# A change to a kernel

A Trainium2 kernel in Tile. Each change is traced through the code before it is run; then its result is given, and at the end why.

## The inputs

From the reference program:

~~~python
D_MODEL = 2048
BATCH = 1
SEQ = 256
DEPTH = 1
MIX_WIDTH = D_MODEL
ATTN_WIDTH = MIX_WIDTH // 2
CONV_WIDTH = MIX_WIDTH - ATTN_WIDTH
HEAD_DIM = 128
N_HEADS = ATTN_WIDTH // HEAD_DIM
CONV_GROUP = 128
N_CONV_GROUPS = CONV_WIDTH // CONV_GROUP
CONV_K = 3
IN_WIDTH = 3 * ATTN_WIDTH + 3 * CONV_WIDTH
MOBA_BLOCK = 256
MOBA_TOPK = 3
Q_CHUNK = 32
D_FF = 5632
FFN_CONV_K = 3
EPS = 1e-6
NEG_INF = -1e30
kernel_name = "hybrid_moba_shortconv_convffn_block"
_drawn_inputs = setup_inputs
def setup_inputs(seed: int = 0) -> dict:
    key = jax.random.key(seed)
    ks = jax.random.split(key, 20)
    f32 = jnp.float32
    nrm = lambda k, shape, s: jax.random.normal(k, shape, f32) * s
    gain = lambda k, shape: 1.0 + 0.02 * jax.random.normal(k, shape, f32)
    return {
        "x": jax.random.normal(ks[0], (BATCH, SEQ, D_MODEL), f32),
        "c": jax.random.normal(ks[1], (BATCH, D_MODEL), f32),
        "w_ada": nrm(ks[2], (DEPTH, D_MODEL, 6 * D_MODEL), 0.5 * D_MODEL ** -0.5),
        "b_ada": nrm(ks[3], (DEPTH, 6 * D_MODEL), 0.02),
        "norm1_g": gain(ks[4], (DEPTH, D_MODEL)),
        "w_in": nrm(ks[5], (DEPTH, D_MODEL, IN_WIDTH), D_MODEL ** -0.5),
        "q_norm_g": gain(ks[6], (DEPTH, HEAD_DIM)),
        "k_norm_g": gain(ks[7], (DEPTH, HEAD_DIM)),
        "conv_w": nrm(ks[8], (DEPTH, CONV_K, CONV_WIDTH), CONV_K ** -0.5),
        "conv_b": nrm(ks[9], (DEPTH, CONV_WIDTH), 0.02),
        "attn_out_g": gain(ks[10], (DEPTH, ATTN_WIDTH)),
        "conv_out_g": gain(ks[11], (DEPTH, CONV_WIDTH)),
        "w_out": nrm(ks[12], (DEPTH, MIX_WIDTH, D_MODEL), MIX_WIDTH ** -0.5),
        "norm2_g": gain(ks[13], (DEPTH, D_MODEL)),
        "w_ffn_up": nrm(ks[14], (DEPTH, D_MODEL, 2 * D_FF), D_MODEL ** -0.5),
        "ffn_conv_w": nrm(ks[15], (DEPTH, FFN_CONV_K, 2 * D_FF), FFN_CONV_K ** -0.5),
        "ffn_conv_b": nrm(ks[16], (DEPTH, 2 * D_FF), 0.02),
        "w_ffn_down": nrm(ks[17], (DEPTH, D_FF, D_MODEL), D_FF ** -0.5),
    }
def setup_inputs(seed=0):
    import zlib
    import numpy as np
    out = dict(_drawn_inputs(seed))
    spreads = {}
    factors = {'norm1_g': 7.366,
     'q_norm_g': 8.0,
     'k_norm_g': 8.0,
     'conv_b': 8.0,
     'attn_out_g': 8.0,
     'conv_out_g': 8.0,
     'norm2_g': 8.0,
     'ffn_conv_b': 8.0}
    for name, (base, spread) in spreads.items():
        noise = np.random.default_rng([zlib.crc32(name.encode()), seed]).standard_normal(out[name].shape)
        drawn = base * np.exp(spread * noise) if base else spread * noise
        out[name] = __import__('jax').numpy.asarray(drawn.astype(out[name].dtype))
    for name, factor in factors.items():
        out[name] = (out[name] * factor).astype(out[name].dtype)
    return out
~~~

## The kernel

This version passes the check below.

~~~python
from contextlib import ExitStack
import concourse.bass as bass
import concourse.tile as tile
from concourse import mybir
from concourse.masks import make_identity
from concourse._compat import with_exitstack
F32 = mybir.dt.float32
F32R = mybir.dt.float32r
AF = mybir.ActivationFunctionType
ALU = mybir.AluOpType
AX = mybir.AxisListType
P = 128
D = 2048
S = 256
NK = D // P
ATT = 1024
HD = 128
NH = 8
DFF = 5632
EPS = 1e-6
SCALE = HD ** -0.5
NEG = -1e30
SH1, SC1, G1, SH2, SC2, G2 = range(6)
CFG = {'ada': [[3, 12, 512, False, 51, 12], [3, 0, 512, True, 58, 2], [2, 0, 1024, False, 24, 17],
         [0, 4, 512, True, 5, 6], [2, 8, 1024, False, 28, 20], [1, 8, 1024, False, 7, 15], [4, 4, 512, True, 38, 9],
         [5, 0, 1024, False, 86, 25], [4, 8, 512, False, 46, 13], [0, 2, 256, False, 0, 7], [1, 2, 256, True, 0, 6],
         [4, 0, 512, True, 49, 1], [1, 4, 512, False, 2, 6], [0, 8, 512, True, 11, 8], [3, 4, 512, True, 36, 8],
         [0, 12, 512, False, 15, 9], [4, 12, 512, False, 60, 10], [5, 8, 1024, False, 107, 10]],
 'bufs': [43, 10, 5, 3, 2],
 'turns': [['k', 0, 2], ['c', 0, 2], ['g', 0, 2], ['x', 0, 2], ['v', 0, 2], ['q', 0, 2], ['v', 2, 4], ['x', 2, 4],
           ['k', 2, 4], ['q', 2, 4], ['c', 2, 4], ['g', 2, 4], ['g0', 4, 8], ['x0', 4, 8], ['k0', 4, 8],
           ['v1', 4, 8], ['x1', 4, 8], ['g1', 4, 8], ['q1', 4, 8], ['c1', 4, 8], ['q0', 4, 8], ['v0', 4, 8],
           ['k1', 4, 8], ['c0', 4, 8], ['k0', 8, 16], ['q0', 8, 16], ['q1', 8, 16], ['v0', 8, 16], ['k1', 8, 16],
           ['c0', 8, 16], ['v1', 8, 16], ['x0', 8, 16], ['g0', 8, 16], ['c1', 8, 16], ['x1', 8, 16],
           ['g1', 8, 16]],
 'fill': [[3, 8]],
 'fill_at': [0, 3, 1],
 'tr3': 1,
 'split': [4, 8],
 'segs': [8, 5, 5, 4],
 'heads': [1, 4, 4, 2, 0, 4, 3, 0],
 'head_steps': [1, 1, 2, 3, 4],
 'conv': [[1, 2, 2, 5, 4, 6, 7, 8], [2, 3, 3, 3, 2, 3, 2, 6]],
 'qk': [[2, 6], [0, 7]],
 'norms': [50, 55],
 'x1': 54,
 'fcols': 3,
 'hold': [3, 2, 0],
 'evac': [4, 0, 0],
 'sq': [4, 6, 0],
 'tr': [5, 6, 1],
 'part': 0,
 'up': [[1, 3], [1, 3], [0, 0], [2, 2]],
 'gate': [-21, -14, -2, -11],
 'cls': {'add': 2,
         'h2_rest': 0,
         'att_n': 1,
         'qk_norm': 0,
         'out_norm': 0,
         'cols': -1,
         'conv_q': 1,
         'att_q': 0,
         'up_gate': 2,
         'hold_a': 0,
         'spread': 2,
         'conv_m': 2,
         'ffn_cols': 2,
         'h_chunks': -1,
         'evac_a': -1,
         'evac_down': 1,
         'conv_p': -1,
         'up_conv': 2,
         'att_p': 2,
         'ss_part': 2,
         'up_sum': 0,
         'sq_out': 1,
         'att_s': -1,
         'tr_out': 1,
         'evac': 1,
         'qk_stat': 0,
         'load_x': 0,
         'att_t': 1,
         'att_o': 2,
         'gate_down': 2,
         'conv_g': 0,
         'conv_c': 2,
         'evac_in': 0,
         'qk_root': 0,
         'evac_out': 1},
 'la': 2,
 'h_act': True,
 'h_lag': 1,
 'hi_late': [2, 3, 4, 5, 6, 7, 8, 10, 12, 15, 18, 19, 27, 31, 42, 44, 49, 50, 52, 53, 54, 56, 57, 63, 67, 70, 71,
             75, 76, 78, 80, 82, 86, 89, 90, 92, 93, 95, 96, 98, 100, 107, 108, 109, 110, 113, 115, 117, 118, 119,
             120, 123, 126, 128, 129, 130, 133, 135, 136, 137, 138, 140, 143, 146, 147, 148, 154, 155, 158, 159,
             162, 164, 166, 167, 171, 172, 174, 175, 176, 177, 178, 179, 180, 182, 184, 185, 189, 190, 194, 196]}
@with_exitstack
def tile_block(
    ctx: ExitStack,
    tc: tile.TileContext,
    x, c, w_ada, b_ada, norm1_g, w_in, q_norm_g, k_norm_g, conv_w, conv_b,
    attn_out_g, conv_out_g, w_out, norm2_g, w_up, fcw, fcb, w_down, out,
):
    nc = tc.nc
    mm = nc.tensor.matmul
    act = nc.scalar.activation
    V = nc.vector
    const = ctx.enter_context(tc.tile_pool(name="const", bufs=1))
    sb = ctx.enter_context(tc.tile_pool(name="sb", bufs=1))
    ps = ctx.enter_context(tc.tile_pool(name="ps", bufs=1, space=bass.MemoryType.PSUM))
    ctx.enter_context(tc.manual_schedule())
    def bank(name):
        return ps.tile([P, 512], F32, tag="b", bufs=8, name=name)
    def t2k(name, dt=F32):
        return sb.tile([P, 512], dt, tag="t2k", bufs=N_T2K, name=name)
    def t1k(name, dt=F32):
        return sb.tile([P, 256], dt, tag="t1k", bufs=N_T1K, name=name)
    def small(n, name):
        return sb.tile([P, n], F32, tag="small", bufs=16, name=name, padded_shape=[P, 32])
    def t4k(name):
        return sb.tile([P, 1024], F32, tag="t4k", bufs=N_T4K, name=name)
    N_T2K, N_T1K, N_RAW, N_HL, N_T4K = CFG["bufs"]
    def rows(name, srcs):
        n = sum(r for _, r in srcs)
        t = const.tile([n, P], F32, name=name)
        at = 0
        for src, r in srcs:
            nc.scalar.dma_start(t[at:at + r, :], src)
            at += r
        return t, n
    def by_p(v):
        return v.rearrange("(r p) -> r p", p=P)
    vc, _ = rows("vc", [(by_p(c[0]), 16)])
    vb, nb = rows("vb", [(by_p(norm1_g[0]), 16), (by_p(b_ada[0]), 96)])
    ident = const.tile([P, P], F32, name="ident")
    make_identity(nc, ident)
    ones = const.tile([P, P], F32, name="ones")
    nc.vector.memset(ones, 1.0)
    c32 = const.tile([P, P], F32, name="c32")
    nc.vector.memset(c32, 1.0 / 32.0)
    mask = const.tile([P, 384], F32, name="mask")
    nc.gpsimd.memset(mask, 0.0)
    for a in (0, 256):
        nc.gpsimd.affine_select(out=mask[:, a:a + 128], in_=mask[:, a:a + 128],
                                compare_op=ALU.is_ge, fill=NEG, base=0,
                                pattern=[[-1, 128]], channel_multiplier=1)
    def to_cols(v, n, name):
        p = bank("pv_" + name)
        nc.tensor.transpose(p[:, :n], v[:n, :], ident[:n, :n])
        t = const.tile([P, n], F32, name=name)
        V.tensor_copy(t, p[:, :n])
        return t
    def rsqrt_a(ss, n, scale):
        m, t = small(n, "rsm"), small(n, "rst")
        V.tensor_scalar(m, ss, scale, EPS, op0=ALU.mult, op1=ALU.add)
        act(t, m, AF.Sqrt)
        return m, t
    def rsqrt_b(r, m, t):
        V.reciprocal(out=r, in_=t)
        V.scalar_tensor_tensor(out=t, in0=r, scalar=-0.5, in1=r, op0=ALU.mult, op1=ALU.mult)
        V.tensor_tensor(out=t, in0=t, in1=m, op=ALU.mult)
        V.scalar_tensor_tensor(out=r, in0=t, scalar=1.5, in1=r, op0=ALU.add, op1=ALU.mult)
    def rsqrt(r, ss, n, scale):
        rsqrt_b(r, *rsqrt_a(ss, n, scale))
    pending, ready = [], []
    def want(issue):
        pending.append(issue)
    def load_next():
        if pending:
            t = sb.tile([P, 4, 512], F32, tag="raw", bufs=N_RAW, name="raw")
            pending.pop(0)(t)
            ready.append(t)
    def take():
        t = ready.pop(0)
        return t
    def w_load(w, k0, nk, cols):
        def issue(t):
            if len(cols) == 1:
                a, n = cols[0]
                nc.sync.dma_start(
                    t[:, :nk, :n], w[0, k0 * P:(k0 + nk) * P, a:a + n].rearrange("(k p) f -> p k f", p=P))
            else:
                at = 0
                for a, n in cols:
                    nc.sync.dma_start(
                        t[:, :nk, at:at + n],
                        w[0, k0 * P:(k0 + nk) * P, a:a + n].rearrange("(k p) f -> p k f", p=P))
                    at += n
        return issue
    splits, halfway = [], []
    def split_hi(nk):
        t = take()
        hi = sb.tile([P, 4, 512], F32R, tag="hi", bufs=N_HL, name="hi")
        act(hi[:, :nk], t[:, :nk], AF.Copy)
        halfway.append((t, hi, nk))
    def split_lo():
        t, hi, nk = halfway.pop(0)
        lo = sb.tile([P, 4, 512], F32R, tag="lo", bufs=N_HL, name="lo")
        V.tensor_tensor(out=lo[:, :nk], in0=t[:, :nk], in1=hi[:, :nk].bitcast(F32), op=ALU.subtract)
        splits.append((hi, lo))
        load_next()
    csil = const.tile([P, NK], F32, name="csil")
    crep = const.tile([P, NK, 32], F32, name="crep")
    A1 = const.tile([P, NK], F32, name="A1")
    B1 = const.tile([P, NK], F32, name="B1")
    A2 = const.tile([P, NK], F32, name="A2")
    B2 = const.tile([P, NK], F32, name="B2")
    class Ada:
        def __init__(self, part, c0, n, pe):
            self.part, self.c0, self.n, self.pe = part, c0, n, pe
            self.rows = 2048 // n
            self.tiles = NK // self.rows
            self.nch = n // P
            self.acc = None
        def want(self, r):
            a = self.part * D + self.c0 * P
            k0 = r * self.rows
            def issue(t):
                nc.sync.dma_start(self.view(t), w_ada[0, k0 * P:(k0 + self.rows) * P, a:a + self.n]
                                  .rearrange("(k p) f -> p k f", p=P))
            return issue
        def view(self, t):
            return t.rearrange("p a b -> p (a b)").rearrange("p (k f) -> p k f", f=self.n)
        def consume(self, r):
            t = self.view(take())
            if r == self.tiles - 1 and self.gate():
                a = self.part * D + self.c0 * P
                self.bias = []
                for i in range(0, self.n, 512):
                    b = t2k(f"gb{self.part}_{self.c0}")
                    nc.sync.dma_start(b[0:1, :], b_ada[0:1, a + i:a + i + 512])
                    self.bias.append(b)
            if r == 0:
                what = f"ada{self.part}_{self.c0}"
                self.acc = (bank(what) if self.pe else t4k(what) if self.n > 512 else t2k(what))[:, :self.n]
            for j in range(self.rows):
                i = self.rows * r + j
                if self.pe:
                    q = 32 * (j % 4)
                    mm(self.acc[q:q + 32, :], crep[:, i, :], t[:, j, :],
                       start=(r == 0 and j < 4), stop=(r == self.tiles - 1 and j >= self.rows - 4),
                       tile_position=(0, q))
                elif i == 0:
                    V.tensor_scalar(self.acc, t[:, j, :], csil[:, i:i + 1], None, op0=ALU.mult)
                else:
                    V.scalar_tensor_tensor(out=self.acc, in0=t[:, j, :], scalar=csil[:, i:i + 1],
                                           in1=self.acc, op0=ALU.mult, op1=ALU.add)
            load_next()
        def gate(self):
            return self.part in (G1, G2)
        def evac(self):
            if self.pe:
                ev = t2k(f"adae{self.part}_{self.c0}")[:, :self.n]
                act(ev, self.acc, AF.Copy)
                self.acc = ev
            if self.gate():
                for i, b in enumerate(self.bias):
                    a = self.acc[0:1, i * 512:(i + 1) * 512]
                    V.scalar_tensor_tensor(out=a, in0=b[0:1, :], scalar=32.0 if self.pe else 1.0, in1=a,
                                           op0=ALU.mult, op1=ALU.add)
        def cols(self):
            m = self.nch
            z = small(8, "adaz")[:, :m]
            for h in range(0, m, 4):
                n = min(4, m - h)
                p = bank(f"adac{self.part}_{self.c0}")
                for k in range(n):
                    nc.tensor.transpose(p[:, k * P:(k + 1) * P], self.acc[:, (h + k) * P:(h + k + 1) * P], ident)
                if self.pe:
                    V.tensor_reduce(out=z[:, h:h + n],
                                    in_=p[:, :n * P].rearrange("p (k j r) -> p k j r", j=4, r=32)[:, :, :, 0],
                                    axis=AX.X, op=ALU.add)
                else:
                    for k in range(n):
                        act(self.acc[:, (h + k) * P:(h + k + 1) * P], p[:, k * P:(k + 1) * P], AF.Copy,
                            accum_out=z[:, h + k:h + k + 1])
            done.update((self.part, self.c0 + k) for k in range(m))
            b = bcol[:, self.part * NK + self.c0:self.part * NK + self.c0 + m]
            s = slice(self.c0, self.c0 + m)
            if self.part in (SH1, SH2):
                V.tensor_tensor(out=(B1 if self.part == SH1 else B2)[:, s], in0=z, in1=b, op=ALU.add)
            else:
                A, g = (A1, g1n) if self.part == SC1 else (A2, gain["n2"])
                V.scalar_tensor_tensor(out=z, in0=z, scalar=1.0, in1=b, op0=ALU.add, op1=ALU.add)
                V.tensor_tensor(out=A[:, s], in0=z, in1=g[:, s], op=ALU.mult)
        def spread(self):
            for i in range(0, self.n, 512):
                p = bank(f"adab{self.part}_{self.c0}")
                a = self.acc[:, i:i + 512]
                mm(p, c32 if self.pe else ones, a, start=True, stop=True)
                act(a, p, AF.Copy)
                gB[self.part, self.c0 // 4 + i // 512] = a
    gB = {}
    slots, tasks, extra = [], {}, {}
    def at(i, f, *a):
        tasks.setdefault(i, []).append((CFG["cls"].get(f.__name__, 0), f, a))
    done = set()
    now = [0]
    hT = {}
    pacc = {}
    mainp = {}
    QK = ["q0", "k0", "v0", "q1", "k1", "v1"]
    CV = ["c0", "x0", "g0", "c1", "x1", "g1"]
    COL = {"q0": 0, "q1": 1, "k0": 2, "k1": 3, "v0": 4, "v1": 5, "g0": 6, "g1": 7, "c0": 8, "c1": 9,
           "x0": 10, "x1": 11}
    def halves(v):
        return v[:, :256], v[:, 256:]
    def mm_tok(key, hi, lo, kts, nk, first, last, by_t=False):
        if first:
            mainp[key] = [bank(f"m{key}{t}") for t in range(2)]
        order = [(k, t) for t in range(2) for k in range(nk)] if by_t else [(k, t) for k in range(nk) for t in range(2)]
        for k, t in order:
            o = mainp[key][t]
            a, b = (v[:, t * P:(t + 1) * P] for v in kts[k])
            mm(o, a, hi[:, k], start=(first and k == 0), stop=False)
            mm(o, a, lo[:, k], start=False, stop=False)
            mm(o, b, hi[:, k], start=False, stop=(last and k == nk - 1))
    def evac_in(f):
        if in_last.get(f) == now[0]:
            done.add(f)
        for t in range(2):
            p = mainp[f][t]
            if (f, t) not in pacc:
                pacc[f, t] = t2k(f"pa_{f}{t}")
                act(pacc[f, t], p, AF.Copy)
            else:
                V.tensor_tensor(out=pacc[f, t], in0=p, in1=pacc[f, t], op=ALU.add)
    in_last = {}
    def pair_load(k, f):
        def issue(t):
            nc.sync.dma_start(t.rearrange("p (k h) f -> p k (h f)", k=2),
                              w_in[0, k * P:(k + 2) * P, COL[f] * 512:COL[f] * 512 + 1024]
                              .rearrange("(k p) f -> p k f", p=P))
        return issue
    turns, upto = [], {}
    for f, ka, kb in CFG["turns"]:
        fs, step = ((f,), 4) if f in COL else ((f + "0", f + "1"), 2)
        for g in fs:
            assert upto.get(g, 0) == ka
            upto[g] = kb
        turns += [(fs, k) for k in range(ka, kb, step)]
    assert len(upto) == 12 and set(upto.values()) == {16}
    uses = {}
    for i, (fs, _) in enumerate(turns):
        for f in fs:
            uses.setdefault(f, []).append(i)
    for i, (fs, k) in enumerate(turns):
        def near(f, d):
            u = uses[f]
            n = u.index(i) + d
            return 0 <= n < len(u) and abs(u[n] - i) <= 2
        def go(hi, lo, fs=fs, k=k, new=[not near(f, -1) for f in fs], end=[not near(f, 1) for f in fs]):
            m = 4 // len(fs)
            for h, f in enumerate(fs):
                mm_tok(f, hi[:, h::len(fs)], lo[:, h::len(fs)], [halves(hT[k + j]) for j in range(m)], m, new[h], end[h])
        slots.append((pair_load(k, fs[0]) if len(fs) == 2 else w_load(w_in, k, 4, [(COL[fs[0]] * 512, 512)]), 4, go))
        for f in fs:
            if not near(f, 1):
                at(len(slots), evac_in, f)
            if i == uses[f][-1]:
                in_last[f] = len(slots)
    N_IN = len(slots)
    mixT = {}
    x1, x1T = {}, {}
    ss2 = const.tile([P, 4, 2], F32, name="ss2")
    rAC = {}
    def load_x():
        for t in range(2):
            for f in range(4):
                x1[t, f] = t2k(f"x1_{t}{f}")
                nc.sync.dma_start(x1[t, f], x[0, t * P:(t + 1) * P, f * 512:(f + 1) * 512])
    def evac_a(f):
        done.add("ea")
        for t in range(2):
            y = t2k(f"y{f}{t}")
            V.scalar_tensor_tensor(out=y, in0=mainp["A", f][t], scalar=rAC["A"][:, t:t + 1], in1=gB[G1, f],
                                   op0=ALU.mult, op1=ALU.mult)
            V.tensor_tensor(out=x1[t, f], in0=y, in1=x1[t, f], op=ALU.add)
    def evac_c(f):
        assert "ea" in done and "part" in done
        done.add(f"ev{f}")
        for t in range(2):
            y = t2k(f"z{f}{t}")
            V.scalar_tensor_tensor(out=y, in0=mainp["C", f][t], scalar=rAC["C"][:, t:t + 1], in1=gB[G1, f],
                                   op0=ALU.mult, op1=ALU.mult)
            V.tensor_tensor(out=x1[t, f], in0=y, in1=x1[t, f], op=ALU.add)
    ya = {}
    def hold_a(f):
        assert ("A", f) in done
        for t in range(2):
            ya[t, f] = t2k(f"y{f}{t}")
            act(ya[t, f], mainp["A", f][t], AF.Copy, scale=rAC["A"][:, t:t + 1])
    def evac_out(f):
        assert ("C", f) in done
        done.add(f"ev{f}")
        for t in range(2):
            y = ya[t, f]
            V.scalar_tensor_tensor(out=y, in0=mainp["C", f][t], scalar=rAC["C"][:, t:t + 1], in1=y,
                                   op0=ALU.mult, op1=ALU.add)
            V.tensor_tensor(out=y, in0=y, in1=gB[G1, f], op=ALU.mult)
            V.tensor_tensor(out=x1[t, f], in0=y, in1=x1[t, f], op=ALU.add)
    def sq_out(f):
        assert f"ev{f}" in done
        done.add(f"sq{f}")
        for t in range(2):
            act(t2k("x1s"), x1[t, f], AF.Square, accum_out=ss2[:, f, t:t + 1])
    def tr_out(f):
        assert f"ev{f}" in done
        done.add(f"tr{f}")
        for h in range(2):
            p = bank(f"x1t{f}{h}")
            for k in range(2):
                for t in range(2):
                    nc.tensor.transpose(p[:, k * 256 + t * P:k * 256 + (t + 1) * P],
                                        x1[t, f][:, (2 * h + k) * P:(2 * h + k + 1) * P], ident)
            x1T[f * 2 + h] = t2k(f"x1T{f}{h}")
            act(x1T[f * 2 + h], p, AF.Copy)
    def ss_part():
        assert {"sq0", "sq1", "sq2"} <= done
        done.add("part")
        V.tensor_reduce(out=ss2[:, 3], in_=ss2[:, :3].rearrange("p f t -> p t f"), axis=AX.X, op=ALU.add)
        V.tensor_scalar(ss2[:, 3], ss2[:, 3], 1.0 / D, EPS, op0=ALU.mult, op1=ALU.add)
        act(small(2, "pre"), ss2[:, 3], AF.Sqrt)
    seq = [(g, part, k) for part, k0 in (("A", 0), ("C", 8)) for k in (k0, k0 + 4) for g in (0, 1)]
    seq += [(g, part, k) for g in (2, 3) for part, k0 in (("A", 0), ("C", 8)) for k in (k0, k0 + 4)]
    for n, (f, part, k) in enumerate(seq):
        def go(hi, lo, part=part, f=f, k=k, tf=n == len(seq) - 1):
            mm_tok((part, f), hi, lo, [halves(mixT[k + j]) for j in range(4)], 4, k % 8 == 0, k % 8 == 4, tf)
            if k % 8 == 4:
                done.add((part, f))
        slots.append((w_load(w_out, k, 4, [(f * 512, 512)]), 4, go))
        i = len(slots)
        if f < 3 and k == 4:
            at(i + CFG["hold"][f], hold_a, f)
        elif f < 3 and k == 12:
            at(i + CFG["evac"][f], evac_out, f)
            at(i + CFG["sq"][f], sq_out, f)
            at(i + CFG["tr"][f], tr_out, f)
        elif f == 3 and k == 4:
            at(i, evac_a, f)
            at(i + CFG["part"], ss_part)
    N_OUT = len(slots)
    h2T, gT, zp = {}, {}, {}
    def norm2():
        assert {"tr0", "tr1", "ev3"} <= done
        m, q, r = small(2, "n2m"), small(2, "n2q"), small(2, "n2r")
        for g, i in fill_a:
            g.consume(i)
        for t in range(2):
            act(t2k("x1s"), x1[t, 3], AF.Square, accum_out=q[:, t:t + 1])
        V.scalar_tensor_tensor(out=m, in0=q, scalar=1.0 / D, in1=ss2[:, 3], op0=ALU.mult, op1=ALU.add)
        act(q, m, AF.Sqrt)
        rsqrt_b(r, m, q)
        d = t1k("n2d")
        for t in range(2):
            V.tensor_scalar(d[:, t * P:(t + 1) * P], ident, r[:, t:t + 1], None, op0=ALU.mult)
        p = bank("n2b")
        mm(p[:, :256], ones, d, start=True, stop=True)
        for g, i in fill_b:
            g.consume(i)
        rB.append(t1k("rB"))
        act(rB[0], p[:, :256], AF.Copy)
        h2_chunks(range(cut[0]), p[:, :256])
    rB = []
    def h2_rest(ks):
        h2_chunks(ks, rB[0])
    def h2_chunks(ks, rB):
        assert all((part, c) in done for part in (SC2, SH2) for c in ks)
        ts = {}
        for n in range(len(ks) + 1):
            if n < len(ks):
                k = ks[n]
                xt = x1T[k // 2][:, (k % 2) * 256:(k % 2) * 256 + 256]
                t = ts[k] = t1k("h2f")
                V.scalar_tensor_tensor(out=t, in0=xt, scalar=A2[:, k:k + 1], in1=rB, op0=ALU.mult, op1=ALU.mult)
                h2T[k] = t2k(f"h2_{k}", F32R)
                act(h2T[k][:, :256], t, AF.Identity, bias=B2[:, k:k + 1])
            if n:
                k = ks[n - 1]
                V.scalar_tensor_tensor(out=h2T[k][:, 256:], in0=ts[k], scalar=B2[:, k:k + 1],
                                       in1=h2T[k][:, :256].bitcast(F32), op0=ALU.add, op1=ALU.subtract)
    at(N_OUT, evac_c, 3)
    at(N_OUT + CFG["tr3"], tr_out, 3)
    at(N_OUT, norm2)
    ub, uy = {}, {}
    def up_sum(grp):
        new = grp not in ub
        c = [t2k(f"ub{grp}") for _ in range(2)]
        for ft in range(4):
            act(c[ft // 2][:, (ft % 2) * 256:(ft % 2) * 256 + 256], zp[grp][ft][:, 256:], AF.Copy)
        for ft in range(4):
            d = c[ft // 2][:, (ft % 2) * 256:(ft % 2) * 256 + 256]
            V.tensor_tensor(out=d, in0=zp[grp][ft][:, :256], in1=d, op=ALU.add)
        if new:
            ub[grp] = c
        else:
            for a, b in zip(ub[grp], c):
                V.tensor_tensor(out=a, in0=a, in1=b, op=ALU.add)
        del zp[grp]
    def up_conv(grp):
        uy[grp] = [t2k(f"uy{grp}") for _ in range(2)]
        for w in range(2):
            for j in range(2):
                i = w * 44 + 2 * grp + j
                b, y = (v[w][:, j * 256:(j + 1) * 256] for v in (ub[grp], uy[grp]))
                act(y, b, AF.Identity, bias=fcols[3][:, i:i + 1], scale=fcols[2][:, i:i + 1])
        for w in range(2):
            for j in range(2):
                i = w * 44 + 2 * grp + j
                b, y = (v[w][:, j * 256:(j + 1) * 256] for v in (ub[grp], uy[grp]))
                V.scalar_tensor_tensor(out=y[:, 1:], in0=b[:, :255], scalar=fcols[1][:, i:i + 1], in1=y[:, 1:],
                                       op0=ALU.mult, op1=ALU.add)
                V.scalar_tensor_tensor(out=y[:, 2:], in0=b[:, :254], scalar=fcols[0][:, i:i + 1], in1=y[:, 2:],
                                       op0=ALU.mult, op1=ALU.add)
        del ub[grp]
        act(uy[grp][0], uy[grp][0], AF.Silu)
    def up_gate(grp):
        g, u = uy.pop(grp)
        V.tensor_tensor(out=g, in0=g, in1=u, op=ALU.mult)
        hi, lo = t2k(f"gh{grp}", F32R), t2k(f"gl{grp}", F32R)
        act(hi, g, AF.Copy)
        V.tensor_tensor(out=lo, in0=g, in1=hi.bitcast(F32), op=ALU.subtract)
        for j in range(2):
            gT[2 * grp + j] = (hi[:, j * 256:(j + 1) * 256], lo[:, j * 256:(j + 1) * 256])
    dacc = {}
    def evac_down(seg, f):
        assert seg < len(SEGS) - 1 or f"gd{f}" in done
        done.add(f"ed{seg}{f}")
        for t in range(2):
            p = mainp["D", seg, f][t]
            if seg == 0:
                dacc[t, f] = t2k(f"da{t}{f}")
                act(dacc[t, f], p, AF.Copy)
            elif seg < len(SEGS) - 1:
                V.tensor_tensor(out=dacc[t, f], in0=p, in1=dacc[t, f], op=ALU.add)
            else:
                y = t2k(f"d{f}{t}")
                V.tensor_tensor(out=y, in0=p, in1=gB[G2, f], op=ALU.mult)
                V.tensor_tensor(out=y, in0=y, in1=x1[t, f], op=ALU.add)
                nc.sync.dma_start(out[0, t * P:(t + 1) * P, f * 512:(f + 1) * 512], y)
    def gate_down(f):
        assert f"ed{len(SEGS) - 2}{f}" in done
        done.add(f"gd{f}")
        for t in range(2):
            V.tensor_tensor(out=dacc[t, f], in0=dacc[t, f], in1=gB[G2, f], op=ALU.mult)
            V.tensor_tensor(out=x1[t, f], in0=dacc[t, f], in1=x1[t, f], op=ALU.add)
    SEGS, a = [], 0
    for n in CFG["segs"]:
        SEGS.append((a, a + n))
        a += n
    NS, *cut = CFG["split"]
    for seg, (ga, gb_) in enumerate(SEGS):
        turns = [((0, 16), range(ga, gb_))]
        if seg == 0:
            turns = [(ks, range(NS)) for ks in zip([0] + cut, cut + [16])] + [((0, 16), range(NS, gb_))]
        for ks, grps in turns:
            for grp in grps:
                for k in range(ks[0], ks[1], 4):
                    def go(hi, lo, grp=grp, k=k, ks=ks):
                        if k == ks[0]:
                            zp[grp] = [bank(f"z{grp}_{ft}") for ft in range(4)]
                        order = [(j, ft) for ft in range(4) for j in range(4)]
                        if grp == 0:
                            order.sort()
                        def wide(j, ft):
                            mm(zp[grp][ft], hi[:, j, ft * P:(ft + 1) * P], h2T[k + j],
                               start=k + j == ks[0], stop=k + j == ks[1] - 1)
                        def low(j, ft):
                            mm(zp[grp][ft][:, :256], lo[:, j, ft * P:(ft + 1) * P], h2T[k + j][:, :256],
                               start=False, stop=False)
                        for i in range(0, 16, 4):
                            four = order[i:i + 4]
                            early = [e for e in four if k + 4 < ks[1] or k + e[0] == ks[0]]
                            for e in early:
                                wide(*e)
                            for e in four:
                                low(*e)
                            for e in four:
                                if e not in early:
                                    wide(*e)
                    slots.append((w_load(w_up, k, 4, [(grp * 256, 256), (DFF + grp * 256, 256)]), 4, go))
                at(len(slots), up_sum, grp)
                if ks[1] == 16:
                    at(len(slots) + CFG["up"][seg][0], up_conv, grp)
                    at(len(slots) + CFG["up"][seg][1], up_gate, grp)
        ka, kb = 2 * ga, 2 * gb_
        if seg == len(SEGS) - 1:
            for f in range(4):
                at(len(slots) + CFG["gate"][f], gate_down, f)
        if seg == 1:
            UP_3 = len(slots)
        cuts = {18: (4, 4, 4, 3, 3), 16: (4, 4, 4, 4), 14: (4, 4, 3, 3), 12: (4, 4, 4), 10: (4, 3, 3), 8: (3, 3, 2), 6: (2, 2, 2)}[kb - ka]
        parts = []
        for f in range(0, 4, 2):
            k = ka
            for n in cuts:
                parts += [(f, k, n), (f + 1, k, n)]
                k += n
        for f, k, n in parts:
            def go(hi, lo, seg=seg, f=f, k=k, n=n, ka=ka, kb=kb):
                last = k + n == kb
                mm_tok(("D", seg, f), hi, lo, [gT[k + j] for j in range(n)], n, k == ka, last,
                       last and seg == len(SEGS) - 1)
            slots.append((w_load(w_down, k, n, [(f * 512, 512)]), n, go))
            if k + n == kb:
                at(len(slots), evac_down, seg, f)
    ready_at = {}
    def spread_loads(g, a, span):
        for r in range(g.tiles):
            s = a + r * span // g.tiles
            extra.setdefault(s, []).append((g, r))
        at(s + 1, g.evac)
        at(s + 2, g.spread if g.gate() else g.cols)
        ready_at.update({(g.part, g.c0 + k): s + 2 for k in range(g.nch)})
    ada_init = [Ada(SC1, 0, 256, True), Ada(SH1, 0, 256, True)]
    def h_chunks(ks):
        assert all((part, k) in done for k in ks for part in (SC1, SH1))
        ts = {}
        for n in range(len(ks) + 1):
            if n < len(ks):
                k = ks[n]
                xt = xnT[k // 2][:, (k % 2) * 256:(k % 2) * 256 + 256]
                t = ts[k] = t1k("hf")
                if CFG["h_act"]:
                    act(t, xt, AF.Identity, scale=A1[:, k:k + 1], bias=B1[:, k:k + 1])
                else:
                    V.tensor_scalar(t, xt, A1[:, k:k + 1], B1[:, k:k + 1], op0=ALU.mult, op1=ALU.add)
                hT[k] = t2k(f"h{k}", F32R)
                act(hT[k][:, :256], t, AF.Copy)
            if n:
                k = ks[n - 1]
                V.tensor_tensor(out=hT[k][:, 256:], in0=ts[k], in1=hT[k][:, :256].bitcast(F32), op=ALU.subtract)
    fill = []
    for part, c0 in CFG["fill"]:
        g = Ada(part, c0, 512, True)
        fill += [(g, r) for r in range(g.tiles)]
    n0, n1, n2 = CFG["fill_at"]
    extra.setdefault(N_OUT - 1, []).extend(fill[:n0])
    fill_a, fill_b = fill[n0:n0 + n1], fill[n0 + n1:n0 + n1 + n2]
    for i, (g, r) in enumerate(fill):
        if i >= n0 + n1 + n2:
            extra.setdefault(N_OUT + (i - n0 - n1 - n2) // 2, []).append((g, r))
        if r == g.tiles - 1:
            a = N_OUT + 1 + max(0, (i - n0 - n1 - n2) // 2)
            at(a, g.evac)
            at(a + 1, g.cols)
            ready_at.update({(g.part, g.c0 + k): a + 1 for k in range(4)})
    for part, c0, n, pe, a, span in CFG["ada"]:
        spread_loads(Ada(part, c0, n, pe), a, span)
    by_slot = {}
    for k in range(2, NK):
        by_slot.setdefault(max(ready_at[SC1, k], ready_at[SH1, k]) + CFG["h_lag"], []).append(k)
    for i, ks in by_slot.items():
        at(i, h_chunks, ks)
    for k in range(cut[0], NK, 4):
        at(max(N_OUT + 1, *(ready_at[part, k + j] + 1 for part in (SC2, SH2) for j in range(4))),
           h2_rest, range(k, k + 4))
    ssq = const.tile([P, 32], F32, name="ssq")
    rqk = const.tile([P, 32], F32, name="rqk")
    ssA = const.tile([P, 2], F32, name="ssA")
    def col(which, t, h):
        return (h // 4) * 16 + (0 if which == "q" else 8) + t * 4 + h % 4
    def qk_stat(f):
        which, half = f[0], int(f[1])
        done.add(f + "s")
        assert f in done
        for t in range(2):
            y = t2k("sqj")
            for j in range(4):
                i = col(which, t, 4 * half + j)
                act(y[:, j * P:(j + 1) * P], pacc[f, t][:, j * P:(j + 1) * P], AF.Square,
                    accum_out=ssq[:, i:i + 1])
    def qk_rs(half):
        return ssq[:, 16 * half:16 * half + 16], rqk[:, 16 * half:16 * half + 16]
    rs = {}
    def qk_root(half):
        assert f"q{half}s" in done and f"k{half}s" in done
        rs[half] = rsqrt_a(qk_rs(half)[0], 16, 1.0 / HD)
    def qk_norm(half):
        rsqrt_b(qk_rs(half)[1], *rs[half])
        done.add(f"qk{half}")
        i = col("q", 0, 4 * half)
        V.tensor_scalar(rqk[:, i:i + 8], rqk[:, i:i + 8], SCALE, None, op0=ALU.mult)
        for t in range(2):
            i = col("k", t, 4 * half)
            p3 = pacc[f"k{half}", t].rearrange("p (h d) -> p h d", d=HD)
            V.tensor_tensor(out=p3, in0=p3, in1=rqk[:, i:i + 4].unsqueeze(2).to_broadcast([P, 4, HD]),
                            op=ALU.mult)
    att = {}
    ssC = const.tile([P, 2], F32, name="ssC")
    def att_t(h):
        assert f"qk{h // 4}" in done
        p = bank(f"at{h}")
        for i, w in enumerate("qk"):
            for t in range(2):
                nc.tensor.transpose(p[:, i * 256 + t * P:i * 256 + (t + 1) * P],
                                    pacc[f"{w}{h // 4}", t][:, (h % 4) * P:(h % 4 + 1) * P], ident)
        qT, kT = t1k("qT"), t1k("kT")
        act(qT, p[:, :256], AF.Copy, scale=gain["q"])
        act(kT, p[:, 256:], AF.Copy, scale=gain["k"])
        att[h] = [qT, kT]
    def att_s(h):
        qT, kT = att[h]
        p = bank(f"as{h}")
        mm(p[:, :128], qT[:, :128], kT[:, :128], start=True, stop=True)
        mm(p[:, 128:384], qT[:, 128:], kT, start=True, stop=True)
        s = t2k("s")[:, :384]
        V.tensor_tensor(out=s, in0=p[:, :384], in1=mask, op=ALU.add)
        m, z = small(2, "m"), small(2, "z")
        V.reduce_max(out=m[:, 0:1], in_=s[:, :128], axis=AX.X)
        V.reduce_max(out=m[:, 1:2], in_=s[:, 128:], axis=AX.X)
        i, j = (col("q", t, h) for t in range(2))
        V.scalar_tensor_tensor(out=m, in0=m, scalar=-1.0, in1=rqk[:, i:j + 1:j - i], op0=ALU.mult, op1=ALU.mult)
        act(s[:, :128], s[:, :128], AF.Exp, bias=m[:, 0:1], scale=rqk[:, i:i + 1], accum_out=z[:, 0:1])
        act(s[:, 128:], s[:, 128:], AF.Exp, bias=m[:, 1:2], scale=rqk[:, j:j + 1], accum_out=z[:, 1:2])
        att[h] = s, z
    def att_n(h):
        s, z = att[h]
        r = small(2, "r")
        V.reciprocal(out=r, in_=z)
        act(s[:, :128], s[:, :128], AF.Copy, scale=r[:, 0:1])
        act(s[:, 128:], s[:, 128:], AF.Copy, scale=r[:, 1:2])
        att[h] = s
    def att_p(h):
        s = att[h]
        p = bank(f"ap{h}")
        for j in range(3):
            nc.tensor.transpose(p[:, j * P:(j + 1) * P], s[:, j * P:(j + 1) * P], ident)
        pt = t2k("pt")[:, :384]
        act(pt, p[:, :384], AF.Copy)
        att[h] = pt
    def mix_tile(k, src, gcol):
        mixT[k] = t2k(f"mix{k}", F32R)
        q, y = t1k("sq"), t1k("my")
        act(y, src, AF.Copy, scale=gcol)
        act(mixT[k][:, :256], y, AF.Copy)
        act(q, src, AF.Square)
        V.tensor_tensor(out=mixT[k][:, 256:], in0=y, in1=mixT[k][:, :256].bitcast(F32), op=ALU.subtract)
        return q
    def att_o(h):
        assert f"v{h // 4}" in done
        pt = att[h]
        p = bank(f"ao{h}")
        v = [pacc[f"v{h // 4}", t][:, (h % 4) * P:(h % 4 + 1) * P] for t in range(2)]
        mm(p[:, :256], v[0], pt[:, :256], start=True, stop=False)
        mm(p[:, 128:256], v[1], pt[:, 256:], start=False, stop=True)
        att[h] = (p, mix_tile(h, p[:, :256], gain["A"][:, h:h + 1]))
    sums = {}
    def add_square(w, q, first, last):
        if first:
            sums[w] = q
            return
        V.tensor_tensor(out=sums[w], in0=sums[w], in1=q, op=ALU.add)
        if last:
            p = bank("ss" + w)
            for t in range(2):
                mm(p[:, t:t + 1], sums[w][:, t * P:(t + 1) * P], ones[:, 0:1], start=True, stop=True)
            V.tensor_copy(ssA if w == "A" else ssC, p[:, :2])
    def att_q(h):
        _, q = att.pop(h)
        done.add(f"ss{h}")
        add_square("A", q, len([1 for g in range(8) if f"ss{g}" in done]) == 1,
                   all(f"ss{g}" in done for g in range(8)))
    def out_norm(w, s):
        assert all(f"ss{h}" in done for h in range(8)) if w == "A" else {"cq0", "cq1"} <= done
        r = const.tile([P, 2], F32, name="r" + w)
        rsqrt(r, s, 2, 1.0 / ATT)
        rAC[w] = r
    for half in range(2):
        for w in "qk":
            at(in_last[f"{w}{half}"], qk_stat, f"{w}{half}")
        i = max(in_last[f"{w}{half}"] for w in "qk")
        at(i + CFG["qk"][half][0], qk_root, half)
        at(i + CFG["qk"][half][1], qk_norm, half)
        n = i + CFG["qk"][half][1]
        for j in range(4):
            h = 4 * half + j
            for i, f in zip([0] + CFG["head_steps"], (att_t, att_s, att_n, att_p, att_o, att_q)):
                at(n + CFG["heads"][h] + i, f, h)
    at(CFG["norms"][0], out_norm, "A", ssA)
    cv, cq = {}, {}
    def conv_p(half):
        assert f"c{half}" in done and f"x{half}" in done
        done.add(f"p{half}")
        for t in range(2):
            a, b = pacc[f"c{half}", t], pacc[f"x{half}", t]
            V.tensor_tensor(out=a, in0=a, in1=b, op=ALU.mult)
    def tr_tok(f, h):
        p = bank(f"tr{f}{h}")
        for k in range(2):
            for t in range(2):
                nc.tensor.transpose(p[:, k * 256 + t * P:k * 256 + (t + 1) * P],
                                    pacc[f, t][:, (2 * h + k) * P:(2 * h + k + 1) * P], ident)
        return p
    def conv_c(half, h):
        assert f"p{half}" in done
        p = t2k("cp")
        act(p, tr_tok(f"c{half}", h), AF.Copy)
        for k in range(2):
            i = 4 * half + 2 * h + k
            s = p[:, k * 256:(k + 1) * 256]
            y = t1k("cv")
            act(y, s, AF.Identity, bias=gain["cb"][:, i:i + 1], scale=gain["cw"][2][:, i:i + 1])
            V.scalar_tensor_tensor(out=y[:, 1:], in0=s[:, :255], scalar=gain["cw"][1][:, i:i + 1], in1=y[:, 1:],
                                   op0=ALU.mult, op1=ALU.add)
            V.scalar_tensor_tensor(out=y[:, 2:], in0=s[:, :254], scalar=gain["cw"][0][:, i:i + 1], in1=y[:, 2:],
                                   op0=ALU.mult, op1=ALU.add)
            cv[i] = y
    def conv_g(half, h):
        assert f"g{half}" in done
        done.add(f"gm{half}{h}")
        p = tr_tok(f"g{half}", h)
        for k in range(2):
            y = cv[4 * half + 2 * h + k]
            V.tensor_tensor(out=y, in0=p[:, k * 256:(k + 1) * 256], in1=y, op=ALU.mult)
    def conv_m(half, h):
        assert f"gm{half}{h}" in done
        for k in range(2):
            i = 4 * half + 2 * h + k
            cq[i] = mix_tile(8 + i, cv.pop(i), gain["C"][:, i:i + 1])
    def conv_q(half):
        done.add(f"cq{half}")
        for j in range(4):
            add_square("C", cq.pop(4 * half + j), half == 0 and j == 0, half == 1 and j == 3)
    for half in range(2):
        xl, gl = max(in_last[f"x{half}"], in_last[f"c{half}"]), in_last[f"g{half}"]
        o = CFG["conv"][half]
        at(xl + o[0], conv_p, half)
        at(xl + o[1], conv_c, half, 0)
        at(xl + o[2], conv_c, half, 1)
        at(gl + o[3], conv_g, half, 0)
        at(gl + o[4], conv_g, half, 1)
        at(gl + o[5], conv_m, half, 0)
        at(gl + o[6], conv_m, half, 1)
        at(gl + o[7], conv_q, half)
    at(CFG["norms"][1], out_norm, "C", ssC)
    at(CFG["x1"], load_x)
    LA = CFG["la"]
    consume = []
    steps = [("a", g, r) for g in ada_init for r in range(g.tiles)]
    consume += steps[:2] + [("w", 0)] + steps[2:] + [("w", 1)]
    for i in range(len(slots)):
        if i == N_OUT:
            consume += [("a", g, r) for g, r in fill_a + fill_b]
        if i + LA < len(slots):
            consume.append(("w", i + LA))
        consume += [("a", g, r) for g, r in extra.get(i, [])]
    for e in consume:
        want(slots[e[1]][0] if e[0] == "w" else e[1].want(e[2]))
    xr = []
    for t in range(2):
        r = sb.tile([P, 4, 512], F32, tag="hi", bufs=N_HL, name="xr").rearrange("p a b -> p (a b)")
        nc.sync.dma_start(r, x[0, t * P:(t + 1) * P, :])
        xr.append(r)
    for _ in range(N_RAW):
        load_next()
    ccol = to_cols(vc, 16, "ccol")
    act(csil, ccol, AF.Silu)
    V.tensor_copy(crep, csil.unsqueeze(2).to_broadcast([P, NK, 32]))
    s2 = small(2, "n1t")
    junk = sb.tile([P, 4, 512], F32, tag="lo", bufs=N_HL, name="j1").rearrange("p a b -> p (a b)")
    for t in range(2):
        act(junk, xr[t], AF.Square, accum_out=s2[:, t:t + 1])
    r1 = small(2, "n1r")
    rsqrt(r1, s2, 2, 1.0 / D)
    for a, b in ((0, 256), (256, 1024), (1024, 2048)):
        for t in range(2):
            V.tensor_scalar(xr[t][:, a:b], xr[t][:, a:b], r1[:, t:t + 1], None, op0=ALU.mult)
    for _, g, r in steps[:2]:
        g.consume(r)
    vbc = to_cols(vb, nb, "vbc")
    g1n, bcol = vbc[:, 0:16], vbc[:, 16:112]
    xnT = {}
    def xn_cols(js):
        for j in js:
            p = bank(f"xn{j}")
            for k in range(2):
                for t in range(2):
                    nc.tensor.transpose(p[:, k * 256 + t * P:k * 256 + (t + 1) * P],
                                        xr[t][:, (2 * j + k) * P:(2 * j + k + 1) * P], ident)
            xnT[j] = t2k(f"xnT{j}")
            act(xnT[j], p, AF.Copy)
    xn_cols([0])
    ada_init[0].evac()
    ada_init[0].cols()
    split_hi(slots[0][1])
    split_lo()
    xn_cols([1, 2])
    ada_init[1].consume(0)
    xn_cols([3, 4, 5])
    ada_init[1].consume(1)
    ada_init[1].evac()
    ada_init[1].cols()
    h_chunks(range(2))
    xn_cols([6, 7])
    split_hi(slots[1][1])
    split_lo()
    v1, n1 = rows("v1", [(by_p(norm2_g[0]), 16), (conv_w[0].rearrange("k (r p) -> (k r) p", p=P), 24),
                         (by_p(conv_b[0]), 8), (by_p(attn_out_g[0]), 8), (by_p(conv_out_g[0]), 8),
                         (q_norm_g, 1), (k_norm_g, 1)])
    vf = [rows(f"vf{k}", [(by_p(src), 88)])[0] for k, src in
          enumerate((fcw[0, 0], fcw[0, 1], fcw[0, 2], fcb[0]))]
    fcols, gain = [], {}
    def ffn_cols():
        v1c = to_cols(v1, n1, "v1c")
        gain.update(n2=v1c[:, 0:16], cw=[v1c[:, 16 + 8 * k:24 + 8 * k] for k in range(3)], cb=v1c[:, 40:48],
                    A=v1c[:, 48:56], C=v1c[:, 56:64], q=v1c[:, 64:65], k=v1c[:, 65:66])
        for k, v in enumerate(vf):
            fcols.append(to_cols(v, 88, f"fc{k}"))
    at(CFG["fcols"], ffn_cols)
    for i in range(len(slots)):
        more = i + LA < len(slots)
        hi_late = i == N_OUT or i in CFG["hi_late"]
        if more and not hi_late:
            split_hi(slots[i + LA][1])
        now[0] = i
        todo = sorted(tasks.pop(i, []), key=lambda e: e[0])
        for c, f, a in todo:
            if c < 2:
                f(*a)
        if more and hi_late:
            split_hi(slots[i + LA][1])
        if more:
            split_lo()
        for c, f, a in todo:
            if c == 2:
                f(*a)
        hi, lo = splits.pop(0)
        slots[i][2](hi, lo)
        for g, r in extra.get(i, []):
            g.consume(r)
    for i in sorted(tasks):
        for _, f, a in sorted(tasks[i], key=lambda e: e[0]):
            f(*a)
_INS = ['x', 'c', 'w_ada', 'b_ada', 'norm1_g', 'w_in', 'q_norm_g', 'k_norm_g', 'conv_w', 'conv_b',
        'attn_out_g', 'conv_out_g', 'w_out', 'norm2_g', 'w_ffn_up', 'ffn_conv_w', 'ffn_conv_b',
        'w_ffn_down']
_OUTS = [((1, 256, 2048), 'float32')]
def kernel(**inputs):
    import numpy as _np
    import concourse.bacc as _bacc
    import concourse.tile as _tile
    from concourse import mybir as _mybir
    from concourse.bass_utils import run_bass_kernel_spmd as _run
    nc = _bacc.Bacc("TRN2", target_bir_lowering=False, num_devices=1)
    arrays, args = {}, []
    for name in _INS:
        a = _np.ascontiguousarray(inputs[name])
        arrays[f"in_{name}_dram"] = a
        args.append(nc.dram_tensor(f"in_{name}_dram", a.shape, _mybir.dt.from_np(a.dtype), kind="ExternalInput").ap())
    for i, (shape, dtype) in enumerate(_OUTS):
        dt = _mybir.dt.from_np(_np.dtype(dtype))
        args.append(nc.dram_tensor(f"out_{i}_dram", shape, dt, kind="ExternalOutput").ap())
    with _tile.TileContext(nc) as tc:
        tile_block(tc, *args)
    r = _run(nc, [arrays], core_ids=[0])
    got = tuple(r.results[0][f"out_{i}_dram"] for i in range(len(_OUTS)))
    return got[0]
~~~

## The check

Each version is built for the chip and then run in the instruction-level simulator with its race detector on. The run must end, and the outputs must be finite and agree with the reference within bounds. A version can fail by a data race, a semaphore race, a deadlock, NaN or inf, wrong values, a read of memory that it has not written, or a refusal by the build. The simulator fills memory that was never written with NaN and refuses most reads of bytes that still belong to an earlier tile. Tile gives a tile its slot at its first write; tiles of one tag take their slots in the order in which the code first writes them, while other ready work may be reordered; a deadlock over slots is found when the kernel is built.

## Change 1, to the kernel above

~~~diff
--- before.py
+++ after.py
@@ -26,7 +26,7 @@
          [5, 0, 1024, False, 86, 25], [4, 8, 512, False, 46, 13], [0, 2, 256, False, 0, 7], [1, 2, 256, True, 0, 6],
          [4, 0, 512, True, 49, 1], [1, 4, 512, False, 2, 6], [0, 8, 512, True, 11, 8], [3, 4, 512, True, 36, 8],
          [0, 12, 512, False, 15, 9], [4, 12, 512, False, 60, 10], [5, 8, 1024, False, 107, 10]],
- 'bufs': [43, 10, 5, 3, 2],
+ 'bufs': [42, 10, 5, 3, 2],
  'turns': [['k', 0, 2], ['c', 0, 2], ['g', 0, 2], ['x', 0, 2], ['v', 0, 2], ['q', 0, 2], ['v', 2, 4], ['x', 2, 4],
            ['k', 2, 4], ['q', 2, 4], ['c', 2, 4], ['g', 2, 4], ['g0', 4, 8], ['x0', 4, 8], ['k0', 4, 8],
            ['v1', 4, 8], ['x1', 4, 8], ['g1', 4, 8], ['q1', 4, 8], ['c1', 4, 8], ['q0', 4, 8], ['v0', 4, 8],
~~~

### Trace

1. The only hunk: `CFG["bufs"]` goes from `[43, 10, 5, 3, 2]` to `[42, 10, 5, 3, 2]`. `N_T2K` drops to 42, so tag `t2k` ([P, 512], 4-byte, 2 KiB) loses one slot. No shape, index, PSUM bank, semaphore or other tag changes. SBUF shrinks by 2 KiB per partition, so space cannot become the problem.

2. The question is whether 42 slots hold every set of `t2k` tiles that must be live together. Slots are numbered first. The input turns give 12 pair slots (0–11), 12 singles (12–23) and 12 double turns (24–47), so `N_IN`=48. `seq` has 16 entries, so `N_OUT`=64. Seg 0 up: groups 0–3 over k 0–8 (64–71), again over 8–16 (72–79), groups 4–7 at 80–95. Seg 0 down: 96–111. Seg 1 up (groups 8–12): 112–131. Seg 1 down: 132–143, cuts (4,3,3).

3. Input phase. `pacc` reaches 24 tiles by slot 7. `h_chunks` for k=8–11 falls at slot 23: 24 pacc + hT4–7 (4) + hT8–11 (4) + xnT4–7 (4) + one Ada accumulator = 37. At slot 38, 24 pacc + 8 hT + a few `s`/`pt` tiles is about 36. This phase fits in 42.

4. Output phase. Around 54–61: 16 mixT + 8 x1 + at most 6 `ya` or x1T + two or three Ada tiles, about 33. It fits too.

5. Seg 0. From `h2_chunks`, h2T holds 16 tiles until the last up group; x1 holds 8 until the last segment's `evac_down`. Each group leaves `gh` and `gl`, 2 tiles. At `up_conv(7)` (slot 97): 16+8+14 gT+2 `ub`+2 `uy` = 42, exactly full. At slot 103 `dacc` for f0: 40+2 = 42.

6. At slot 104 `evac_down(0,1)` asks for two more, 44 by program order. Is that fatal? The ACT copy waits, but PE slots 104 and 105 have their `hi`/`lo` split already and read only finished gT. After f3, k=0 (slot 105), gT0–3 (4 tiles) are released and the wait ends. This demand is over 43 as well, so program-order excess alone does not decide; what can release a slot does.

7. Seg 1, last group, `up_conv(12)` at slot 132+1=133. Held: h2T 16 (segs 2 and 3 still read them), x1 8, dacc 8 (`dacc[t, f]` is added to until the last segment), gT of groups 8–11 = 8 (`up_gate(11)` ran at 128+3=131). That is 40. `up_sum(12)` at 132 writes `ub[12]`, 2 tiles: 42, all slots taken.

8. Then `act(y, b, AF.Identity, bias=fcols[3]...)` makes the first write of `uy[12][0]`, the 43rd tile. What could free a slot?
 - `ub[12][0]`: its last readers are the `V.scalar_tensor_tensor` calls that update this same `y`, so they come after the blocked write. `ub[12][1]` needs `uy[12][1]`, first written later still.
 - gT16–19 (groups 8, 9): last read by f3 at slot 139; groups 10 and 11 later.
 - h2T, x1, dacc: needed in segs 2–3.

9. Can PE reach 139 as in step 6? Slot 136 is (f0, k=23, n=3) and reads gT[23..25]; gT24 and gT25 come from `up_gate(12)` at 135, which needs `uy[12]`. PE stops there. ACT is also stuck before the splits for 136 onward. Could slots 138 and 139 be moved ahead? Tag `hi` has 3 buffers in write order; 136, 137 and 138 would hold them, and 139 cannot get one until 136 is done. Nothing releases gT16–19.

10. With 43 slots, `uy[12][0]` takes the 43rd; the DVE taps on w=0 depend only on that tile and `ub[12][0]`, so `ub[12][0]` is released and `uy[12][1]` follows. In `up_gate(12)`, u is free after the multiply, then 40 + g + `gh` + `gl` = 43. That also needs the 43rd slot, since `lo` is written while g is read. So 43 is the exact minimum here.

11. Remaining effects: no operand changes and no data ordering changes; releases guard reuse. The forecast is a cycle over `t2k` slots at `up_conv(12)`: the write of `uy[12][0]` waits for a slot, and every holder's last reader waits behind that write. It holds on every schedule, and the build should find it as a deadlock.

Verdict before the run: it deadlocks (chance of passing: 4 in 100).

### Result

The version deadlocked.

~~~text
DeadlockException: Deadlock detected!
Tile uy12_7111 (needed by I-7113, InstActivation from kernel.py::506) is waiting for a slot of tag 't2k' of pool 'sb' (bufs=42); all of that tag's slots are held by da00_5790, da01_5824, da02_6083, da03_6118, da10_5792, da11_5826, da12_6085, da13_6120, gh10_6841, gh11_7027, gh8_6464, gh9_6654, gl10_6842, gl11_7028, gl8_6465, gl9_6655, h2_0_3845, h2_10_4059, h2_11_4064, h2_12_4230, h2_13_4234, h2_14_4239, h2_15_4244, h2_1_3849, h2_2_3854, h2_3_3859, h2_4_3864, h2_5_3869, h2_6_3874, h2_7_3879, h2_8_4050, h2_9_4054, ub12_7065, ub12_7066, x1_00_3264, x1_01_3266, x1_02_3268, x1_03_3270, x1_10_3272, [cut]
Tile raw_7156 (needed by I-7157, InstDMACopy from kernel.py::180) is waiting for a slot of tag 'raw' (without tag= or offset=, a tile's tag is its name) of pool 'sb' (bufs=5); all of that tag's slots are held by raw_6933, raw_6986, raw_7024, raw_7077, raw_7109.
If the tiles on a line above must be live at the same time, raise bufs= for their tag or give some of them another tag.
  line 954, in kernel: with _tile.TileContext(nc) as tc:
~~~

## Trying a fix

Steps 7 to 10 found it: `uy12_7111`, written by I-7113, lacks a slot among `bufs=42`; the list, cut at its end, names `ub12_7065`, `ub12_7066` and gh/gl 8 to 11. The raw line likely follows from it. Moving `uy` to `t1k`, idle by then, leaves 42.

~~~diff
--- before.py
+++ after.py
@@ -499,14 +499,14 @@
         del zp[grp]
     def up_conv(grp):
-        uy[grp] = [t2k(f"uy{grp}") for _ in range(2)]
+        uy[grp] = [[t1k(f"uy{grp}") for _ in range(2)] for _ in range(2)]
         for w in range(2):
             for j in range(2):
                 i = w * 44 + 2 * grp + j
-                b, y = (v[w][:, j * 256:(j + 1) * 256] for v in (ub[grp], uy[grp]))
+                b, y = ub[grp][w][:, j * 256:(j + 1) * 256], uy[grp][w][j]
                 act(y, b, AF.Identity, bias=fcols[3][:, i:i + 1], scale=fcols[2][:, i:i + 1])
         for w in range(2):
             for j in range(2):
                 i = w * 44 + 2 * grp + j
-                b, y = (v[w][:, j * 256:(j + 1) * 256] for v in (ub[grp], uy[grp]))
+                b, y = ub[grp][w][:, j * 256:(j + 1) * 256], uy[grp][w][j]
                 V.scalar_tensor_tensor(out=y[:, 1:], in0=b[:, :255], scalar=fcols[1][:, i:i + 1], in1=y[:, 1:],
                                        op0=ALU.mult, op1=ALU.add)
@@ -514,13 +514,15 @@
                                        op0=ALU.mult, op1=ALU.add)
         del ub[grp]
-        act(uy[grp][0], uy[grp][0], AF.Silu)
+        for y in uy[grp][0]:
+            act(y, y, AF.Silu)
     def up_gate(grp):
         g, u = uy.pop(grp)
-        V.tensor_tensor(out=g, in0=g, in1=u, op=ALU.mult)
         hi, lo = t2k(f"gh{grp}", F32R), t2k(f"gl{grp}", F32R)
-        act(hi, g, AF.Copy)
-        V.tensor_tensor(out=lo, in0=g, in1=hi.bitcast(F32), op=ALU.subtract)
         for j in range(2):
-            gT[2 * grp + j] = (hi[:, j * 256:(j + 1) * 256], lo[:, j * 256:(j + 1) * 256])
+            a, b = (v[:, j * 256:(j + 1) * 256] for v in (hi, lo))
+            V.tensor_tensor(out=g[j], in0=g[j], in1=u[j], op=ALU.mult)
+            act(a, g[j], AF.Copy)
+            V.tensor_tensor(out=b, in0=g[j], in1=a.bitcast(F32), op=ALU.subtract)
+            gT[2 * grp + j] = (a, b)
     dacc = {}
     def evac_down(seg, f):
~~~

At group 12, and again at group 17, 40 held tiles plus two `ub` tiles fill 42; `gh` and `gl` replace `ub` afterwards. Tag `t1k` has 10 slots, and two overlapping groups need at most 8, starting after the last `rB` reader. Space stays as changed and the arithmetic per element is the same. The risk is a miscounted tile at exactly 42, which seems small. Chance of passing: 92 in 100.

The patched version passed the check.

The pass confirms that 42 slots of `t2k` suffice once `uy` leaves that tag, and that `t1k` takes the extra tiles; it was not run on a chip. Tag `raw` was left as it was and its wait is gone too, which bears out the reading of that line as a consequence. The patch cures the fault and keeps the lowered count. It gives up idle `t1k` slots and splits the Silu and gate operations into halves. At group 12 no `t2k` slot is spare.

## Why change 1 failed

As the message shows, a tile waits while all slots of its tag are held; a slot is freed only after its holder's last use. A cycle arises when every holder's last use sits behind the waiting write. Before the change, a 43rd slot protected `up_conv`: it let the first `uy` tile be written, so the taps on w=0 could run and release the `ub` tile they read.

On a chip. The build stops while the instructions are being ordered, so no program exists and nothing reaches a chip.

The trace in hindsight. Steps 7 to 9 decided it, and they hold: step 7 counts the holders, step 8 finds that none can end first, and step 9 closes the one escape, PE reaching slot 139 before 136.

Step 6 rightly refused to stop at 44 tiles at slot 104, since f3's first turn at slot 105 releases four gT tiles; the build got past it. Steps 3 and 4 used rough sums ("about 36", "about 33"); the message shows only that the build got past those phases.

Step 10's minimum of 43 holds for the code as it stood before the patch, with `uy` in `t2k`; the kernel before the change passed with 43.

To carry over. When a change lowers `bufs` of a shared tag, adds tiles to it or makes them live longer, count the tiles live at each first write, and where the count exceeds the slots ask whether some holder's last use can run without that write, as at slot 104, or waits behind it, as at `up_conv(12)`.
